# A change to a kernel

A Trainium2 kernel in Tile. Each change is traced through the code before it is run; then its result is given, and at the end why.

## The reference

~~~python
import math
import jax, jax.numpy as jnp
from jax import lax
import numpy as np
D_MODEL = 1024
BATCH = 1
SEQ = 1024
DEPTH = 1
MIX_WIDTH = D_MODEL
DIFF_WIDTH = MIX_WIDTH // 2
RET_WIDTH = MIX_WIDTH - DIFF_WIDTH
N_DIFF_HEADS = 4
DIFF_HEAD_DIM = DIFF_WIDTH // N_DIFF_HEADS // 2
DIFF_V_DIM = 2 * DIFF_HEAD_DIM
N_RET_HEADS = 4
RET_HEAD_DIM = RET_WIDTH // N_RET_HEADS
D_FF = 4 * D_MODEL
Q_BLOCK = 128
RET_CHUNK = 128
NORM_EPS = 1e-5
IN_WIDTH = 3 * DIFF_WIDTH + 4 * RET_WIDTH
kernel_name = "hybrid_diffattn_retention_block"
def rms_norm(x, g, eps=NORM_EPS):
    xf = x.astype(jnp.float32)
    y = xf * lax.rsqrt(jnp.mean(xf * xf, axis=-1, keepdims=True) + eps)
    return (y * g.astype(jnp.float32)).astype(x.dtype)
def alibi_slopes(n_heads):
    return jnp.exp2(-8.0 * jnp.arange(1, n_heads + 1, dtype=jnp.float32) / n_heads)
def diff_attention(q, k, v, lam):
    b, s = q.shape[0], q.shape[1]
    nb = s // Q_BLOCK
    scale = DIFF_HEAD_DIM ** -0.5
    slopes = alibi_slopes(N_DIFF_HEADS)
    kpos = jnp.arange(s, dtype=jnp.float32)
    qb = (q * scale).reshape(b, nb, Q_BLOCK, N_DIFF_HEADS, 2, DIFF_HEAD_DIM)
    qb = qb.transpose(1, 0, 3, 4, 2, 5)
    kt = k.transpose(0, 2, 3, 1, 4)
    vt = v.transpose(0, 2, 1, 3)
    def block(args):
        bi, qblk = args
        qpos = (bi * Q_BLOCK + jnp.arange(Q_BLOCK)).astype(jnp.float32)
        dist = qpos[:, None] - kpos[None, :]
        bias = jnp.where(dist >= 0, -slopes[:, None, None] * dist, -jnp.inf)
        scores = jnp.einsum('bhmqd,bhmkd->bhmqk', qblk, kt) + bias[None, :, None]
        p = jax.nn.softmax(scores, axis=-1)
        a = p[:, :, 0] - lam * p[:, :, 1]
        return jnp.einsum('bhqk,bhkv->bhqv', a, vt)
    out = lax.map(block, (jnp.arange(nb), qb))
    return out.transpose(1, 0, 3, 2, 4).reshape(b, s, N_DIFF_HEADS, DIFF_V_DIM)
def retention_chunkwise(q, k, v):
    b, s = q.shape[0], q.shape[1]
    C = RET_CHUNK
    nc = s // C
    log_g = jnp.log1p(-jnp.exp2(-5.0 - jnp.arange(N_RET_HEADS, dtype=jnp.float32)))
    i = jnp.arange(C, dtype=jnp.float32)
    rel = i[:, None] - i[None, :]
    d_intra = jnp.where(rel >= 0, jnp.exp(log_g[:, None, None] * jnp.maximum(rel, 0.0)), 0.0)
    q_decay = jnp.exp(log_g[:, None] * (i + 1.0))[None, :, :, None]
    k_decay = jnp.exp(log_g[:, None] * (C - 1.0 - i))[None, :, :, None]
    chunk_decay = jnp.exp(log_g * C)[None, :, None, None]
    k = k * (RET_HEAD_DIM ** -0.5)
    def to_chunks(t):
        return t.reshape(b, nc, C, N_RET_HEADS, t.shape[-1]).transpose(1, 0, 3, 2, 4)
    def step(state, inp):
        qc, kc, vc = inp
        intra = jnp.einsum('bhqd,bhkd->bhqk', qc, kc) * d_intra[None]
        o = (jnp.einsum('bhqk,bhkv->bhqv', intra, vc)
             + jnp.einsum('bhqd,bhdv->bhqv', qc, state) * q_decay)
        state = state * chunk_decay + jnp.einsum('bhkd,bhkv->bhdv', kc * k_decay, vc)
        return state, o
    state0 = jnp.zeros((b, N_RET_HEADS, RET_HEAD_DIM, RET_HEAD_DIM), jnp.float32)
    _, o = lax.scan(step, state0, (to_chunks(q), to_chunks(k), to_chunks(v)))
    return o.transpose(1, 0, 3, 2, 4).reshape(b, s, N_RET_HEADS, RET_HEAD_DIM)
def setup_inputs(seed: int = 0) -> dict:
    key = jax.random.key(seed)
    ks = jax.random.split(key, 16)
    f32 = jnp.float32
    def nrm(k, shape, scale):
        return jax.random.normal(k, shape, f32) * scale
    return {
        "x": nrm(ks[0], (BATCH, SEQ, D_MODEL), 1.0),
        "norm1_g": 1.0 + nrm(ks[1], (DEPTH, D_MODEL), 0.02),
        "w_in": nrm(ks[2], (DEPTH, D_MODEL, IN_WIDTH), D_MODEL ** -0.5),
        "lambda_q1": nrm(ks[3], (DEPTH, DIFF_HEAD_DIM), 0.1),
        "lambda_k1": nrm(ks[4], (DEPTH, DIFF_HEAD_DIM), 0.1),
        "lambda_q2": nrm(ks[5], (DEPTH, DIFF_HEAD_DIM), 0.1),
        "lambda_k2": nrm(ks[6], (DEPTH, DIFF_HEAD_DIM), 0.1),
        "diff_norm_g": 1.0 + nrm(ks[7], (DEPTH, DIFF_V_DIM), 0.02),
        "ret_norm_g": 1.0 + nrm(ks[8], (DEPTH, RET_WIDTH), 0.02),
        "w_out": nrm(ks[9], (DEPTH, MIX_WIDTH, D_MODEL), MIX_WIDTH ** -0.5),
        "norm2_g": 1.0 + nrm(ks[10], (DEPTH, D_MODEL), 0.02),
        "w_up": nrm(ks[11], (DEPTH, D_MODEL, D_FF), D_MODEL ** -0.5),
        "w_down": nrm(ks[12], (DEPTH, D_FF, D_MODEL), D_FF ** -0.5),
        "final_norm_g": 1.0 + nrm(ks[13], (D_MODEL,), 0.02),
    }
def reference(x, norm1_g, w_in, lambda_q1, lambda_k1, lambda_q2, lambda_k2,
              diff_norm_g, ret_norm_g, w_out, norm2_g, w_up, w_down, final_norm_g):
    b, s = x.shape[0], x.shape[1]
    f32 = jnp.float32
    splits = [DIFF_WIDTH, 2 * DIFF_WIDTH, 3 * DIFF_WIDTH,
              3 * DIFF_WIDTH + RET_WIDTH, 3 * DIFF_WIDTH + 2 * RET_WIDTH,
              3 * DIFF_WIDTH + 3 * RET_WIDTH]
    for l in range(DEPTH):
        lambda_init = 0.8 - 0.6 * math.exp(-0.3 * l)
        h = rms_norm(x, norm1_g[l])
        proj = jnp.einsum('bsd,de->bse', h, w_in[l]).astype(f32)
        dq, dk, dv, rq, rk, rv, rg = jnp.split(proj, splits, axis=-1)
        lam = (jnp.exp(jnp.sum(lambda_q1[l].astype(f32) * lambda_k1[l].astype(f32)))
               - jnp.exp(jnp.sum(lambda_q2[l].astype(f32) * lambda_k2[l].astype(f32)))
               + lambda_init)
        dq = dq.reshape(b, s, N_DIFF_HEADS, 2, DIFF_HEAD_DIM)
        dk = dk.reshape(b, s, N_DIFF_HEADS, 2, DIFF_HEAD_DIM)
        dv = dv.reshape(b, s, N_DIFF_HEADS, DIFF_V_DIM)
        a_out = diff_attention(dq, dk, dv, lam)
        a_out = rms_norm(a_out, diff_norm_g[l]) * (1.0 - lambda_init)
        a_out = a_out.reshape(b, s, DIFF_WIDTH)
        rq = rq.reshape(b, s, N_RET_HEADS, RET_HEAD_DIM)
        rk = rk.reshape(b, s, N_RET_HEADS, RET_HEAD_DIM)
        rv = rv.reshape(b, s, N_RET_HEADS, RET_HEAD_DIM)
        r_out = retention_chunkwise(rq, rk, rv)
        r_out = rms_norm(r_out, ret_norm_g[l].reshape(N_RET_HEADS, RET_HEAD_DIM))
        r_out = r_out.reshape(b, s, RET_WIDTH) * jax.nn.silu(rg)
        mix = jnp.concatenate([a_out, r_out], axis=-1).astype(x.dtype)
        x = x + jnp.einsum('bse,ed->bsd', mix, w_out[l])
        h2 = rms_norm(x, norm2_g[l])
        up = jnp.square(jax.nn.relu(jnp.einsum('bsd,df->bsf', h2, w_up[l])))
        x = x + jnp.einsum('bsf,fd->bsd', up, w_down[l])
    return rms_norm(x, final_norm_g)
_first_inputs = setup_inputs
def setup_inputs(seed=0):
    import zlib
    import numpy as np
    out = dict(_first_inputs(seed))
    spreads = {}
    factors = {'lambda_q1': 4.024,
     'lambda_k1': 2.917,
     'lambda_q2': 8.0,
     'diff_norm_g': 5.299,
     'ret_norm_g': 7.959,
     'norm2_g': 3.582,
     'final_norm_g': 2.733}
    for name, (base, spread) in spreads.items():
        noise = np.random.default_rng([zlib.crc32(name.encode()), seed]).standard_normal(out[name].shape)
        drawn = base * np.exp(spread * noise) if base else spread * noise
        out[name] = __import__('jax').numpy.asarray(drawn.astype(out[name].dtype))
    for name, factor in factors.items():
        out[name] = (out[name] * factor).astype(out[name].dtype)
    return out
_narrow_inputs = setup_inputs
def setup_inputs(seed=0):
    out = dict(_narrow_inputs(seed))
    wider = {'lambda_q2': 12.0, 'diff_norm_g': 3.99, 'ret_norm_g': 4.05, 'final_norm_g': 3.07}
    for name, times in wider.items():
        mean = out[name].mean()
        out[name] = (mean + times * (out[name] - mean)).astype(out[name].dtype)
    return out
_drawn_inputs = setup_inputs
def setup_inputs(seed=0):
    import zlib
    import numpy as np
    out = dict(_drawn_inputs(seed))
    spreads = {}
    factors = {'lambda_q2': 8.0}
    for name, (base, spread) in spreads.items():
        noise = np.random.default_rng([zlib.crc32(name.encode()), seed]).standard_normal(out[name].shape)
        drawn = base * np.exp(spread * noise) if base else spread * noise
        out[name] = __import__('jax').numpy.asarray(drawn.astype(out[name].dtype))
    for name, factor in factors.items():
        out[name] = (out[name] * factor).astype(out[name].dtype)
    return out
~~~

## The kernel

This version passes the check below. Parts that the changes do not touch are left out, as marked.

~~~python
import math
from contextlib import ExitStack
import numpy as np
import concourse.bass as bass
import concourse.tile as tile
from concourse import mybir
from concourse._compat import with_exitstack
F32 = mybir.dt.float32
F32R = mybir.dt.float32r
AF = mybir.ActivationFunctionType
ALU = mybir.AluOpType
P = 128
S = 1024
D = 1024
NB = S // P
KC = D // P
DFF = 4096
NFU = DFF // P
NH = 4
EPS = 1e-5
LAMBDA_INIT = 0.8 - 0.6 * math.exp(-0.3 * 0)
MASKED = -1.0e30
WARM = 10
SLOTS = {"x": 16, "raw": 5, "pair": 12, "m": 5, "p": 4, "tab": 2}
# ... lines 25 to 40 left out
):
    nc = tc.nc
    PSUM = bass.MemoryType.PSUM
    const = ctx.enter_context(tc.tile_pool(name="const", bufs=1))
    small = ctx.enter_context(tc.tile_pool(name="small", bufs=3))
    dram = ctx.enter_context(tc.tile_pool(name="dram", bufs=1, space=bass.MemoryType.DRAM))
    wst = ctx.enter_context(tc.tile_pool(name="wst", bufs=1))
    big = ctx.enter_context(tc.tile_pool(name="big", bufs=1))
    psU = ctx.enter_context(tc.tile_pool(name="psU", bufs=2, space=PSUM))
    psS = ctx.enter_context(tc.tile_pool(name="psS", bufs=2, space=PSUM))
    psT = ctx.enter_context(tc.tile_pool(name="psT", bufs=2, space=PSUM))
    def f(t):
        return t.bitcast(F32)
    def slot(tag, name, shape=(P, 1024), dt=F32):
        return big.tile(list(shape), dt, tag=tag, name=name, bufs=SLOTS[tag])
    def tiny(name, n=1):
        return small.tile([P, n], F32, name=name, tag=f"t{n}", bufs=12 if n < 4 else 6)
    def bank(name):
        return psU.tile([P, 512], F32, tag="u", name=name)
    def banks(name):
        return psS.tile([P, S], F32, tag="s", name=name)
    def tbank(name):
        return psT.tile([P, 512], F32, tag="t", name=name)
    def half(i):
        return slice(i * 512, i * 512 + 512)
    def blk(i):
        return slice(i * P, i * P + P)
    def split(hi, lo, src, lo_eng=None):
        nc.scalar.activation(hi, src, AF.Copy)
        (lo_eng or nc.vector).tensor_tensor(lo, src, f(hi), op=ALU.subtract)
    def weight_tiles(name, pool=None):
        raw = None
        if pool is None:
            raw = wst.tile([P, 1024], F32, tag="wraw", name=f"{name}_raw", bufs=2)
            hi = wst.tile([P, 1024], F32R, tag="whi", name=f"{name}_hi", bufs=2)
            lo = wst.tile([P, 1024], F32R, tag="wlo", name=f"{name}_lo", bufs=2)
        else:
            hi, lo = (slot(pool[i], f"{name}_{i}", dt=F32R) for i in range(2))
        return raw, hi, lo
    def weight(src, name, pool=None):
        raw, hi, lo = weight_tiles(name, pool)
        dst = raw if len(src.shape) == 2 else raw.rearrange("p (a b) -> p a b", a=src.shape[1])
        nc.sync.dma_start(dst, src)
        split(hi, lo, raw)
        return hi, lo
    def rsqrt_mean(dst, ssum, n, tmp):
        nc.vector.tensor_scalar(tmp, ssum, 1.0 / n, EPS, op0=ALU.mult, op1=ALU.add)
        nc.gpsimd.tensor_tensor(dst, tmp, nhalf[:, : dst.shape[-1]], op=ALU.pow)
    gains_sb = const.tile([P, 24], F32, name="gains_sb")
    nc.sync.dma_start(gains_sb, gains)
    g1 = gains_sb[:, 0:8]
    dng = const.tile([P, 1], F32, name="dng")
    nc.vector.tensor_scalar(dng, gains_sb[:, 8:9], 1.0 - LAMBDA_INIT, None, op0=ALU.mult)
    rng = gains_sb[:, 9:13]
    g2c = gains_sb[:, 13:21]
    ident = const.tile([P, P], F32, name="ident")
    maskM = const.tile([P, P], F32, name="maskM")
    ones = const.tile([P, P], F32, name="ones")
    nc.gpsimd.memset(ones, 1.0)
    nhalf = const.tile([P, NB], F32, name="nhalf")
    nc.gpsimd.memset(nhalf, -0.5)
    warm = tbank("warm")
    for i in range(WARM):
        nc.tensor.matmul(warm[:, blk(0)], ones, ones, start=True, stop=True)
    xg_hi = [slot("x", f"xg_hi{c}", dt=F32R) for c in range(KC)]
    xg_lo = [slot("x", f"xg_lo{c}", dt=F32R) for c in range(KC)]
    x_raw = [slot("pair", f"xTraw{c}") for c in range(KC)]
    w_units = {u: weight_tiles(f"w_in{u}") for u in (0, 4)}
    w_units[8] = (slot("raw", "w_in8_raw"),) + weight_tiles("w_in8", ("p", "p"))[1:]
    def load_x(c, lo_=0, n=S):
        cs = slice(lo_, lo_ + n)
        raw, hi, lo = x_raw[c][:, cs], xg_hi[c][:, cs], xg_lo[c][:, cs]
        nc.sync.dma_start(raw, xT[blk(c), cs])
        nc.scalar.activation(hi, raw, AF.Copy, scale=g1[:, c : c + 1])
        nc.vector.scalar_tensor_tensor(
            lo, raw, g1[:, c : c + 1], f(hi), op0=ALU.mult, op1=ALU.subtract
        )
    def load_w(u, i):
        ws_ = slice(i * 256, i * 256 + 256)
        raw, hi, lo = (t[:, ws_] for t in w_units[u])
        nc.sync.dma_start(raw, w_in[u, :, ws_])
        split(hi, lo, raw, nc.gpsimd)
    load_w(0, 0)
    load_x(0, 0, 512)
# ... lines 125 to 130 left out
        load_w(4, i)
        load_w(8, i)
        load_x(2 * i)
        load_x(2 * i + 1)
    w_units = {u: w_units[u][1:] for u in w_units}
    nc.sync.dma_start(ident, consts[:, 1152:1280])
    ss1 = const.tile([P, NB], F32, name="ss1")
    rstd1 = const.tile([P, NB], F32, name="rstd1")
    rstdB = slot("tab", "rstdB")
    for b in range(NB):
        xb = slot("pair", f"xb{b}")
        nc.sync.dma_start(xb, x[blk(b), :])
        nc.scalar.activation(xb, xb, AF.Square, accum_out=ss1[:, b : b + 1])
    for hf in range(2):
        ts = slice(hf * 4, hf * 4 + 4)
        rsqrt_mean(rstd1[:, ts], ss1[:, ts], D, tiny("ms", 4))
        diag = slot("pair", f"diag{hf}", (P, 4, P))
        for i in range(4):
            b = hf * 4 + i
            nc.vector.tensor_scalar(diag[:, i, :], ident, rstd1[:, b : b + 1], None, op0=ALU.mult)
        pb = tbank(f"rstdB_ps{hf}")
        nc.tensor.matmul(pb, ones, diag.rearrange("p a b -> p (a b)"), start=True, stop=True)
        nc.scalar.activation(rstdB[:, half(hf)], pb, AF.Copy)
    tabD = slot("tab", "tabD")
    nc.sync.dma_start(tabD, consts[:, 0:1024])
    nc.sync.dma_start(maskM, consts[:, 1024:1152])
    lv = slot("p", "lv", (P, 4, 64))
    nc.sync.dma_start(lv, lam_vecs.partition_broadcast(P))
    ld = const.tile([P, 2], F32, name="ld")
    lj = slot("p", "lj", (P, 64))
    for i in range(2):
        nc.vector.tensor_tensor_reduce(
            lj, lv[:, 2 * i, :], lv[:, 2 * i + 1, :], 1.0, 0.0, ALU.mult, ALU.add, ld[:, i : i + 1]
        )
    le = const.tile([P, 2], F32, name="le")
    nc.scalar.activation(le, ld, AF.Exp)
    neglam = const.tile([P, 1], F32, name="neglam")
    nc.vector.tensor_tensor(neglam, le[:, 1:2], le[:, 0:1], op=ALU.subtract)
    nc.vector.tensor_scalar(neglam, neglam, -LAMBDA_INIT, None, op0=ALU.add)
    def proj_matmuls(ps, w, hf, c):
        whi, wlo = w
        for a, r, first, last in (
            (whi, xg_hi, c == 0, False),
            (whi, xg_lo, False, False),
            (wlo, xg_hi, False, c == KC - 1),
        ):
            nc.tensor.matmul(ps, a[:, blk(c)], r[c][:, half(hf)], start=first, stop=last)
    def evacuate(dst, ps, tab, scale):
        if scale is None:
            nc.vector.tensor_tensor(dst, ps, tab, op=ALU.mult)
        else:
            nc.vector.scalar_tensor_tensor(dst, ps, scale, tab, op0=ALU.mult, op1=ALU.mult)
    def unit(u, dst, key, row=None, scale=None):
        w = weight(w_in[u], f"w_in{u}")
        t = slot("raw", f"proj{u}")
        tab = rstdB
        if row is not None:
            tab = t
            nc.sync.dma_start(t, decay[row : row + 1, :].partition_broadcast(P))
            nc.vector.tensor_tensor(t, t, rstdB, op=ALU.mult)
        for hf in range(2):
# ... lines 192 to 200 left out
    def q_scale(h):
        return 2.0 ** (8.0 * (h + 1) / NH) / 8.0
    raws = [dict() for _ in range(2 * NH)]
    def projections():
        for h in range(1, NH):
            yield from unit(h, raws[h], "q", scale=q_scale(h))
            yield from unit(4 + h, raws[h], "k")
            yield from unit(8 + h, raws[h], "v")
        for h in range(NH):
            d = raws[NH + h]
            yield from unit(16 + h, d, "k", row=4 + h)
            yield from unit(12 + h, d, "q", row=h)
            yield from unit(20 + h, d, "v")
            yield from unit(24 + h, d, "g")
    def pair(src, name):
        hi, lo = slot("pair", f"{name}_hi", dt=F32R), slot("pair", f"{name}_lo", dt=F32R)
        split(hi, lo, src)
        return hi, lo
    def to_tokens(src, hi_of, lo_of, name):
        for g in range(2):
            pt = tbank(f"{name}_tr{g}")
            for i in range(4):
                nc.tensor.transpose(pt[:, blk(i)], src[:, blk(g * 4 + i)], ident)
            p4 = pt.rearrange("p (a b) -> p a b", a=4)
            nc.scalar.activation(hi_of(g), p4, AF.Copy)
            nc.vector.tensor_tensor(lo_of(g), p4, f(hi_of(g)), op=ALU.subtract)
    def values(src, name):
        vs = [slot("pair", f"{name}_{g}", (P, 4, 2, P), F32R) for g in range(2)]
        to_tokens(src, lambda g: vs[g][:, :, 0, :], lambda g: vs[g][:, :, 1, :], name)
        return lambda j: vs[j // 4][:, j % 4, :, :].rearrange("p a b -> p (a b)")
    def attention(h, mix):
# ... lines 232 to 239 left out
        for hf in range(2):
# ... lines 241 to 254 left out
        ss = tiny("ass", NB)
        rstd = tiny("arstd", NB)
        def scores(t):
            L = (t + 1) * P
# ... lines 259 to 269 left out
            for m in range(2):
# ... lines 271 to 276 left out
                nc.scalar.activation(
                    sb[:, :L], sb[:, :L], AF.Exp, bias=mx[:, m : m + 1], scale=-1.0,
                    accum_out=sm[:, m : m + 1],
                )
                pm.append(sb)
            rs = tiny("rs", 2)
            nc.vector.reciprocal(rs, sm)
            cc = tiny("cc")
            nc.vector.tensor_scalar(
                cc, rs[:, 1:2], sm[:, 0:1], neglam, op0=ALU.mult, op1=ALU.mult
            )
            nc.vector.scalar_tensor_tensor(
                pm[0][:, :L], pm[1][:, :L], cc, pm[0][:, :L], op0=ALU.mult, op1=ALU.add
            )
            return pm[0], rs
        def to_keys(t, A):
            parts = []
            for g0 in range(0, t + 1, 4):
                n = min(4, t + 1 - g0)
                pt = tbank(f"at{h}_{t}_{g0}")
                for i in range(n):
                    nc.tensor.transpose(pt[:, blk(i)], A[:, blk(g0 + i)], ident)
                a2 = slot("pair", f"a{h}_{t}_{g0}", (P, 2, 512), F32R)
                ahi, alo = a2[:, 0, : n * P], a2[:, 1, : n * P]
                nc.scalar.activation(ahi, pt[:, : n * P], AF.Copy)
                nc.vector.tensor_tensor(alo, pt[:, : n * P], f(ahi), op=ALU.subtract)
                parts += [(ahi[:, blk(i)], alo[:, blk(i)]) for i in range(n)]
            return parts
        def weighted(t, parts, rs):
            po = tbank(f"av{h}_{t}")
            for j, (ahi, alo) in enumerate(parts):
                nc.tensor.matmul(po[:, :256], ahi, v(j), start=(j == 0), stop=False)
                nc.tensor.matmul(po[:, :256], alo, v(j), start=False, stop=(j == t))
            o1 = small.tile([P, P], F32, name="o1", tag="o", bufs=2)
            nc.scalar.activation(o1, po[:, P:256], AF.Copy, scale=rs[:, 0:1])
            nc.vector.scalar_tensor_tensor(
                o[:, t, :], po[:, 0:P], rs[:, 0:1], o1, op0=ALU.mult, op1=ALU.add
            )
            oj = small.tile([P, P], F32, name="oj", tag="oj", bufs=1)
            nc.scalar.activation(oj, o[:, t, :], AF.Square, accum_out=ss[:, t : t + 1])
        def finish(g):
            gs = slice(g * 4, g * 4 + 4)
            rsqrt_mean(rstd[:, gs], ss[:, gs], P, tiny("ams", 4))
            pt = tbank(f"amt{h}_{g}")
            for i in range(4):
                t = g * 4 + i
                nc.scalar.activation(o[:, t, :], o[:, t, :], AF.Copy, scale=rstd[:, t : t + 1])
                nc.tensor.transpose(pt[:, blk(i)], o[:, t, :], ident)
            nc.scalar.activation(mix[:, half(g)], pt, AF.Copy, scale=dng)
        yield 3
        ahead = scores(0)
        yield 2
        for n in range(len(late)):
            late.pop(0)()
        for t in range(NB):
            A, rs = ahead
            if t + 1 < NB:
                ahead = scores(t + 1)
            parts = to_keys(t, A)
            yield 1.4
            weighted(t, parts, rs)
            if t == 5:
                finish(0)
            yield 1.2
        late.append(lambda: finish(1))
    def retention(h, mix):
        d = raws[NH + h]
        kt = d.pop("k")
        khi, klo = pair(kt, f"k_r{h}")
        qt = d.pop("q")
        qs = [slot("pair", f"q_r{h}_{g}", (P, 4, 2, P), F32R) for g in range(2)]
        for g in range(2):
            q4 = qt[:, half(g)].rearrange("p (a b) -> p a b", a=4)
            split(qs[g][:, :, 0, :], qs[g][:, :, 1, :], q4)
        kd = [slot("pair", f"kd{h}_{i}", (P, NB, P), F32R) for i in range(2)]
        to_tokens(
            kt,
# ... lines 354 to 362 left out
        nc.scalar.activation(sg, gt, AF.Sigmoid)
        nc.vector.tensor_tensor(gt, gt, sg, op=ALU.mult)
        o = slot("m", f"ro{h}", (P, NB, P))
        ss = tiny("rss", NB)
        rstd = tiny("rrstd", NB)
        pst = banks(f"state{h}")
        def steps():
            st = None
            step = 0
            for g in range(2):
                ps = banks(f"rs{h}_{g}")
                for i in range(4):
                    c = g * 4 + i
                    q2 = qs[g][:, i, :, :].rearrange("p a b -> p (a b)")
                    o2 = i * 256
                    nc.tensor.matmul(
                        ps[:, o2 : o2 + 256], khi[:, blk(c)], q2, start=(i % 2 == 0), stop=False,
                        skip_group_check=True,
                    )
                    nc.tensor.matmul(
                        ps[:, o2 : o2 + P], klo[:, blk(c)], q2[:, :P], start=False, stop=True,
                        skip_group_check=True,
                    )
                p4 = ps.rearrange("p (a t b) -> p a t b", a=4, t=2)
                w = slot("tab", f"rw{h}_{g}", (P, 4, P))
                nc.scalar.activation(w, p4[:, :, 1, :], AF.Copy)
                nc.vector.tensor_tensor(w, p4[:, :, 0, :], w, op=ALU.add)
                nc.vector.tensor_tensor(
                    w, w, maskM.unsqueeze(1).to_broadcast([P, 4, P]), op=ALU.mult
                )
                a2 = slot("pair", f"ra{h}_{g}", (P, 2, 512), F32R)
                ahi, alo = a2[:, 0, :], a2[:, 1, :]
                split(ahi, alo, w.rearrange("p a b -> p (a b)"))
                yield step
                step += 1
                for i in range(4):
                    c = g * 4 + i
                    po = tbank(f"rp{h}_{c}")[:, :256]
                    if c:
                        for a in range(2):
                            nc.tensor.matmul(po, qs[g][:, i, a, :], st, start=(a == 0), stop=False)
                    nc.tensor.matmul(po, ahi[:, blk(i)], v(c), start=(c == 0), stop=False)
                    nc.tensor.matmul(po, alo[:, blk(i)], v(c), start=False, stop=True)
                    if c < NB - 1:
                        for a in range(2):
                            nc.tensor.matmul(
                                pst[:, :256], kd[a][:, c, :], v(c),
                                start=(c == 0 and a == 0), stop=(a == 1), skip_group_check=True,
                            )
                        s1 = small.tile([P, P], F32, name="s1", tag="s1", bufs=1)
                        nc.scalar.activation(s1, pst[:, P:256], AF.Copy)
                        nc.vector.tensor_tensor(s1, pst[:, :P], s1, op=ALU.add)
                        st = small.tile([P, 256], F32R, name="st", bufs=2, tag="st")
                        split(st[:, :P], st[:, P:], s1)
                    o1 = small.tile([P, P], F32, name="o1", tag="o", bufs=2)
                    nc.scalar.activation(o1, po[:, P:256], AF.Copy)
                    nc.vector.tensor_tensor(o[:, c, :], po[:, 0:P], o1, op=ALU.add)
                    oj = small.tile([P, P], F32, name="oj", tag="oj", bufs=1)
                    nc.scalar.activation(oj, o[:, c, :], AF.Square, accum_out=ss[:, c : c + 1])
                    yield step
                    step += 1
        def finish(g):
            gs = slice(g * 4, g * 4 + 4)
            rsqrt_mean(rstd[:, gs], ss[:, gs], P, tiny("rms", 4))
            pt2 = tbank(f"rmt{h}_{g}")
            for i in range(4):
                c = g * 4 + i
                nc.scalar.activation(o[:, c, :], o[:, c, :], AF.Copy, scale=rstd[:, c : c + 1])
                nc.tensor.transpose(pt2[:, blk(i)], o[:, c, :], ident)
            nc.vector.scalar_tensor_tensor(
                mix[:, half(g)], pt2, rng[:, h : h + 1], gt[:, half(g)], op0=ALU.mult, op1=ALU.mult
            )
        for step in steps():
            yield 3 if step in (0, 5) else 2.25
            if step == 0:
                for n in range(len(late)):
                    late.pop(0)()
            if step == 6:
                finish(0)
        if h < NH - 1:
            late.append(lambda: finish(1))
        else:
            finish(1)
    mixes = {}
    mix_parts = {}
    x1 = {}
    def out_pass(th, ch):
        two = banks(f"op{th}{ch}")
        ps = [two[:, half(0)], two[:, half(1)], bank(f"op{th}{ch}_2"), bank(f"op{th}{ch}_3")]
        for hd in range(2 * NH):
            if hd % 2 == 0:
                src = w_out[hd * P : hd * P + 256, half(ch)].rearrange("(i p) c -> p i c", p=P)
                whi, wlo = weight(src, f"w_out{th}{ch}{hd}")
            if ch == 0:
                m2 = slot("x", f"mx{hd}_{th}", (P, 2, 512), F32R)
                split(m2[:, 0, :], m2[:, 1, :], mixes[hd][:, half(th)])
                mix_parts[hd, th] = (m2[:, 0, :], m2[:, 1, :])
            mhi, mlo = mix_parts[hd, th]
            ws_ = half(hd % 2)
            for b in range(4):
                for m, r, first, last in (
                    (mhi, whi, hd == 0, False),
                    (mlo, whi, False, False),
                    (mhi, wlo, False, hd == 2 * NH - 1),
                ):
                    nc.tensor.matmul(ps[b], m[:, blk(b)], r[:, ws_], start=first, stop=last)
            yield
        for b in range(4):
            xb = x1[th * 4 + b][:, half(ch)]
            nc.vector.tensor_tensor(xb, ps[b], xb, op=ALU.add)
    ps0 = {}
    for hf in range(2):
        ps0[8, hf] = bank(f"pj8_{hf}")
    for u in (0, 4):
        t = banks(f"pj{u}")
        ps0[u, 0], ps0[u, 1] = t[:, half(0)], t[:, half(1)]
    for c in range(KC):
        for u in (0, 4, 8):
            for hf in range(2):
                proj_matmuls(ps0[u, hf], w_units[u], hf, c)
    for u, key, scale in ((0, "q", q_scale(0)), (4, "k", None), (8, "v", None)):
        t = slot("raw", f"proj{u}")
        for hf in range(2):
# ... lines 486 to 488 left out
    def fill(n=1):
        for _ in range(n):
            next(filler, None)
    def need(h, keys):
        while not all(k in raws[h] for k in keys):
            next(filler)
    late = []
    owed = 8
    def run(chain, rate=1):
        nonlocal owed
        for eighths in chain:
            owed += eighths * rate
            if owed >= 1:
                fill(int(owed))
                owed -= int(owed)
# ... lines 504 to 507 left out
    for h in range(NH):
        need(NH + h, "qkvg")
        mixes[NH + h] = slot("p", f"mix{NH + h}")
        if h == NH - 1:
# ... lines 512 to 514 left out
            run(retention(h, mixes[NH + h]), 0.25)
        else:
            run(retention(h, mixes[NH + h]))
    for b in range(NB):
        x1[b] = slot("raw" if b < 4 else "pair", f"x1_{b}")
        nc.sync.dma_start(x1[b], x[blk(b), :])
    fill(100)
    ss2 = const.tile([P, 2, NB], F32, name="ss2")
    r2 = const.tile([P, NB], F32, name="r2")
    x1_dram = [dram.tile([P, D], F32, name=f"x1d{b}", tag=f"x1d{b}", bufs=1) for b in range(NB)]
    hf32, hops = {}, {}
    def squares(th, ch):
        for b in range(th * 4, th * 4 + 4):
            junk = slot("tab", f"sq2_{b}_{ch}", (P, 512))
            nc.scalar.activation(
                junk, x1[b][:, half(ch)], AF.Square, accum_out=ss2[:, ch, b : b + 1]
            )
    def h_operand(name, src2, tag):
        hi = slot(tag, f"h{name}_hi", (P, 2, 512), F32R)
        lo = slot(tag, f"h{name}_lo", (P, 2, 512), F32R)
        split(hi, lo, src2)
        return hi, lo
    def second_norm(th):
        ts = slice(th * 4, th * 4 + 4)
        nc.vector.tensor_tensor(ss2[:, 0, ts], ss2[:, 0, ts], ss2[:, 1, ts], op=ALU.add)
        rsqrt_mean(r2[:, ts], ss2[:, 0, ts], D, tiny("n2", 4))
        xn = []
        for b in range(th * 4, th * 4 + 4):
            t = slot("pair" if th == 0 else "m" if b < 6 else "p", f"xn{b}")
            if th == 0 or b % 2:
                nc.vector.tensor_scalar(t, x1[b], r2[:, b : b + 1], None, op0=ALU.mult)
            else:
                nc.scalar.activation(t, x1[b], AF.Copy, scale=r2[:, b : b + 1])
            nc.sync.dma_start(x1_dram[b], x1[b])
            xn.append(t)
        yield
        for kk in range(2):
            for cp in range(2):
                tag = ("m" if kk == 0 else "p") if th else "tab" if kk and cp else "pair"
                t2 = slot(tag, f"hf{th}{kk}{cp}", (P, 2, 512))
                for i in range(2):
                    c = kk * 4 + cp * 2 + i
                    pt = tbank(f"hT{th}_{c}")
                    for j in range(4):
                        nc.tensor.transpose(pt[:, blk(j)], xn[j][:, blk(c)], ident)
                    nc.scalar.activation(t2[:, i, :], pt, AF.Copy, scale=g2c[:, c : c + 1])
                    if i == 0:
                        yield
                hf32[kk, th, cp] = t2
                if th == 0:
                    hops[f"B{kk + 1}1", cp] = h_operand(f"B{kk + 1}1_{cp}", t2, "x")
                yield
    def h_sum(key):
        for cp in range(2):
            b11, b21 = hf32[0, 0, cp], hf32[1, 0, cp]
            b12, b22 = hf32[0, 1, cp], hf32[1, 1, cp]
            dst, a, b, tag = {
                "T1": (b11, b12, b11, "pair"),
                "T2": (b11, b22, b11, "x"),
                "T3": (b12, b22, b12, "pair"),
                "T4": (b21, b21, b11, "pair"),
            }[key]
            nc.vector.tensor_tensor(dst, a, b, op=ALU.subtract)
            hops[key, cp] = h_operand(f"{key}_{cp}", dst, tag)
    NP = NFU // 2
    U_KEYS = ("A11", "S1", "S2", "S4", "S3", "A12", "A22")
    u_dram = {
        (k, g): dram.tile([P, 2, 512], F32, name=f"ud_{k}_{g}", tag=f"ud_{k}_{g}", bufs=1)
# ... lines 583 to 585 left out
    def w_ops(p):
        def factors(name, tags):
            return [
                slot(t, f"{name}{n}{p}", dt=F32R)
                if t in SLOTS
                else wst.tile([P, 1024], F32R, tag=t, name=f"{name}{n}{p}", bufs=2)
                for n, t in zip(("hi", "lo"), tags)
            ]
# ... lines 594 to 622 left out
        yield
    def up_product(ps, a, bname, first=True, chunks=range(4)):
        ahi, alo = a
        for c in chunks:
            bhi, blo = (t[:, c % 2, :] for t in hops[bname, c // 2])
            for l, r, f_, s_ in (
                (ahi, bhi, c == 0, False),
                (ahi, blo, False, False),
                (alo, bhi, False, c == 3),
            ):
                nc.tensor.matmul(
                    ps, l[:, blk(c)], r, start=first and f_, stop=s_, skip_group_check=True
                )
    up_state = {}
    def up_begin(p):
        gen = w_ops(p)
        return gen, next(gen)
    def up_head(p, begun=None):
        gen, ops = begun or up_begin(p)
        X = bank(f"upX{p}")
        YW = banks(f"upYW{p}")
        Y, W = YW[:, half(0)], YW[:, half(1)]
# ... lines 645 to 656 left out
        yield
    def up_middle(p, summed=False):
        gen, ops, X, W, sc, ca = up_state[p]
        if not summed:
# ... lines 661 to 671 left out
        yield
    def store(key, p, src):
        nc.sync.dma_start(u_dram[key, p // 2][:, p % 2, :], src)
    def relu2(t):
        nc.scalar.activation(t, t, AF.Relu)
        nc.scalar.activation(t, t, AF.Square)
    def up_tail(p):
        gen, ops, X, W, sc, ca = up_state.pop(p)
        Z = tbank(f"upZ{p}")
# ... lines 681 to 706 left out
        def load(k, n):
            t = slot("raw", f"dw{key}{g}{k}{n}", (P, 2, 512))
            nc.sync.dma_start(t, w_down[k, n, g].rearrange("p (a b) -> p a b", a=2))
            return t
# ... lines 711 to 734 left out
    def down_ops(akey, bkey, g):
        tag = ("whi", "wlo", "whi", "wlo", "wraw", "wraw")[n_down[0] % 6]
        n_down[0] += 1
        a = wst.tile([P, 2, 512], F32, tag=tag, name=f"da{akey}{g}", bufs=2)
        nc.sync.dma_start(a, u_dram[akey, g])
        ops = []
        for n, src in (("a", a), ("b", down_right(bkey, g))):
            hi = slot("x", f"d{n}hi{akey}{g}", (P, 2, 512), F32R)
            lo = slot("x", f"d{n}lo{akey}{g}", (P, 2, 512), F32R)
            split(hi, lo, src)
            ops += [hi, lo]
        return ops
    def down_matmuls(ps, ops, b, first, last):
        ahi, alo, bhi, blo = ops
        for j in range(2):
            for l, r, f_, s_ in (
                (ahi, bhi, j == 0, False),
                (ahi, blo, False, False),
                (alo, bhi, False, j == 1),
            ):
                nc.tensor.matmul(
                    ps, l[:, j, blk(b)], r[:, j, :],
                    start=first and f_, stop=last and s_, skip_group_check=True,
                )
    def add_to(b, hf, ps):
        xb = x1[b][:, half(hf)]
        nc.vector.tensor_tensor(xb, ps, xb, op=ALU.add)
    final = {}
    def half_square(b, hf):
        y = final[b][0] if b in final else slot("pair", f"y{b}")
        part = tiny("sf")
        nc.scalar.activation(y[:, half(hf)], x1[b][:, half(hf)], AF.Square, accum_out=part)
        return y, part
    def final_begin(b):
        y, part = half_square(b, 1)
        mean = tiny("mf")
        nc.vector.tensor_scalar(mean, part, 1.0 / D, EPS, op0=ALU.mult, op1=ALU.add)
        xb = x1[b][:, half(1)]
        nc.vector.tensor_tensor(xb, xb, gfB[:, half(1)], op=ALU.mult)
        final[b] = y, mean
    def final_end(b):
        y, part = half_square(b, 0)
        mean, rf = final.pop(b)[1], tiny("rf")
        nc.vector.tensor_scalar(mean, part, 1.0 / D, mean, op0=ALU.mult, op1=ALU.add)
        nc.gpsimd.tensor_tensor(rf, mean, nhalf[:, :1], op=ALU.pow)
        nc.scalar.activation(y[:, half(1)], x1[b][:, half(1)], AF.Copy, scale=rf)
        nc.sync.dma_start(out[blk(b), half(1)], y[:, half(1)])
        nc.vector.scalar_tensor_tensor(
            y[:, half(0)], x1[b][:, half(0)], rf, gfB[:, half(0)], op0=ALU.mult, op1=ALU.mult
        )
        nc.sync.dma_start(out[blk(b), half(0)], y[:, half(0)])
    for _ in out_pass(0, 1):
        pass
    squares(0, 0)
    squares(0, 1)
    filler = second_norm(0)
    for n, _ in enumerate(out_pass(1, 0)):
        if n not in (1, 2):
            fill()
    squares(1, 0)
    begun = [up_begin(0)]
    next(begun[0][0])
# ... lines 797 to 807 left out
    fill(100)
    first = [up_middle(p, True) for p in range(2)]
    for key in ("T1", "T2", "T3"):
        h_sum(key)
# ... lines 812 to 827 left out
    plan = (
        ("A11", "B11", "X", True, ((0, 0),)),
        ("S1", "T1", "Y", True, ((1, 1),)),
        ("S2", "T2", "X", False, ((0, 1),)),
        ("S4", "B22", "Y", False, ((0, 1),)),
        ("S3", "T3", "X", False, ((1, 0), (1, 1))),
        ("A12", "B21", "Y", True, ((0, 0),)),
        ("A22", "T4", "X", True, ((1, 0),)),
    )
    NG = NP // 2
    LAST = 4
    gfB = slot("tab", "gfB")
    nc.sync.dma_start(gfB, gf.partition_broadcast(P))
    ps = {}
    for i, (ak, bk, which, fresh, adds) in enumerate(plan):
        if fresh:
            if which == "X":
                t = [banks(f"dX{i}_{n}") for n in range(2)]
                ps[which] = [t[b // 2][:, half(b % 2)] for b in range(4)]
            else:
                ps[which] = [bank(f"dY{i}_0"), bank(f"dY{i}_1"), tbank(f"dY{i}_2"), tbank(f"dY{i}_3")]
        tail = i == len(plan) - 1
        kept = []
        for g in range(NG):
            ops = down_ops(ak, bk, g)
            if tail and g >= NG - LAST:
                kept.append((g, ops))
                continue
            for b in range(4):
                down_matmuls(ps[which][b], ops, b, fresh and g == 0, g == NG - 1)
            if i == 0 and g >= 2:
                for b in (g - 2,) if g < NG - 1 else range(g - 2, NB):
                    x1[b] = slot("m" if b < 5 else "p", f"x1r{b}")
                    nc.sync.dma_start(x1[b], x1_dram[b])
        for b in (0, 2, 1, 3):
            for g, ops in kept:
                down_matmuls(ps[which][b], ops, b, False, g == NG - 1)
            for th, hf in adds:
                add_to(th * 4 + b, hf, ps[which][b])
            if i == len(plan) - 3:
                final_begin(b)
            elif i == len(plan) - 2:
                final_end(b)
                final_begin(4 + b)
            elif tail:
                final_end(4 + b)
def _constants():
    i = np.arange(P)[:, None]
    c = np.arange(S)[None, :]
    dist = (c - (S - P) - i).astype(np.float64)
    tabD = np.where(dist <= 0, dist, MASKED)
    mask = (np.arange(P)[:, None] <= np.arange(P)[None, :]).astype(np.float64)
    consts = np.concatenate([tabD, mask, np.eye(P)], axis=1).astype(np.float32)
    log_g = np.log1p(-np.exp2(-5.0 - np.arange(NH, dtype=np.float64)))[:, None]
    pos = np.arange(S, dtype=np.float64)[None, :]
    decay = np.concatenate(
        [np.exp(log_g * pos), np.exp(-log_g * pos) * P**-0.5], axis=0
    ).astype(np.float32)
    return consts, decay
def _arrays(inputs):
    a = {k: np.asarray(v) for k, v in inputs.items()}
    x = a["x"][0]
    w_in = a["w_in"][0]
    nu = w_in.shape[1] // P
    def units(w):
        n = w.shape[1] // P
        return w.reshape(KC, P, n, P).transpose(2, 1, 0, 3).reshape(n, P, D)
    gains = np.zeros((P, 24), np.float32)
# ... lines 896 to 915 left out
def kernel(**inputs):
# ... lines 917 to 920 left out
    args = {
        k: nc.dram_tensor(f"in_{k}", v.shape, mybir.dt.from_np(v.dtype), kind="ExternalInput").ap()
        for k, v in arrays.items()
    }
    out = nc.dram_tensor("out_y", (S, D), F32, kind="ExternalOutput").ap()
# ... lines 926 to 930 left out
~~~

## The check

Each version is built for the chip and then run in the instruction-level simulator with its race detector on. The run must end, and the outputs must be finite and agree with the reference within bounds. A version can fail by a data race, a semaphore race, a deadlock, NaN or inf, wrong values, a read of memory that it has not written, or a refusal by the build. The simulator fills memory that was never written with NaN and refuses most reads of bytes that still belong to an earlier tile. Tile gives a tile its slot at its first write; tiles of one tag take their slots in the order in which the code first writes them, while other ready work may be reordered; a deadlock over slots is found when the kernel is built. The race detector takes semaphore waits and drains, with what follows from them, as order. Queue order serves between TensorE's matmuls and transposes, except in the row-tile case below; on another engine it does not order a compute instruction's write after an earlier compute instruction's read, whatever the distance. It also counts as data races, when nothing orders them, two engines on one PSUM bank and 32-partition quadrant, reads included; two matmuls from different row tiles of one tiling mode into one bank and quadrant; and two Pool instructions in which different Q7 cores both read or both write the same 16 partitions, the cores being counted from each operand's start partition. A wait on an engine's compute instruction covers its earlier compute instructions. Most reads of SBUF or PSUM bytes last written under another tensor's name are refused, padding included.

## Change 1, to the kernel above

~~~diff
--- before.py
+++ after.py
@@ -83,15 +83,20 @@
         nc.sync.dma_start(dst, src)
         split(hi, lo, raw)
         return hi, lo
-    def rsqrt_mean(dst, ssum, n, tmp):
-        nc.vector.tensor_scalar(tmp, ssum, 1.0 / n, EPS, op0=ALU.mult, op1=ALU.add)
-        nc.gpsimd.tensor_tensor(dst, tmp, nhalf[:, : dst.shape[-1]], op=ALU.pow)
+    def rsqrt(dst, ssum, eps):
+        nc.vector.tensor_scalar(dst, ssum, eps, None, op0=ALU.add)
+        nc.gpsimd.tensor_tensor(dst, dst, nhalf[:, : dst.shape[-1]], op=ALU.pow)
+    def mean_square(junk, src, accum):
+        nc.scalar.activation(junk, src, AF.Square, scale=D**-0.5, accum_out=accum)
     gains_sb = const.tile([P, 24], F32, name="gains_sb")
     nc.sync.dma_start(gains_sb, gains)
     g1 = gains_sb[:, 0:8]
     dng = const.tile([P, 1], F32, name="dng")
-    nc.vector.tensor_scalar(dng, gains_sb[:, 8:9], 1.0 - LAMBDA_INIT, None, op0=ALU.mult)
-    rng = gains_sb[:, 9:13]
+    nc.vector.tensor_scalar(
+        dng, gains_sb[:, 8:9], (1.0 - LAMBDA_INIT) * P**0.5, None, op0=ALU.mult
+    )
+    rng = const.tile([P, 4], F32, name="rng")
+    nc.vector.tensor_scalar(rng, gains_sb[:, 9:13], P**0.5, None, op0=ALU.mult)
     g2c = gains_sb[:, 13:21]
     ident = const.tile([P, P], F32, name="ident")
     maskM = const.tile([P, P], F32, name="maskM")
@@ -140,10 +145,10 @@
     for b in range(NB):
         xb = slot("pair", f"xb{b}")
         nc.sync.dma_start(xb, x[blk(b), :])
-        nc.scalar.activation(xb, xb, AF.Square, accum_out=ss1[:, b : b + 1])
+        mean_square(xb, xb, ss1[:, b : b + 1])
     for hf in range(2):
         ts = slice(hf * 4, hf * 4 + 4)
-        rsqrt_mean(rstd1[:, ts], ss1[:, ts], D, tiny("ms", 4))
+        rsqrt(rstd1[:, ts], ss1[:, ts], EPS)
         diag = slot("pair", f"diag{hf}", (P, 4, P))
         for i in range(4):
             b = hf * 4 + i
@@ -314,9 +319,9 @@
             )
             oj = small.tile([P, P], F32, name="oj", tag="oj", bufs=1)
             nc.scalar.activation(oj, o[:, t, :], AF.Square, accum_out=ss[:, t : t + 1])
+        def roots(n0, n1):
+            rsqrt(rstd[:, n0:n1], ss[:, n0:n1], P * EPS)
         def finish(g):
-            gs = slice(g * 4, g * 4 + 4)
-            rsqrt_mean(rstd[:, gs], ss[:, gs], P, tiny("ams", 4))
             pt = tbank(f"amt{h}_{g}")
             for i in range(4):
                 t = g * 4 + i
@@ -335,8 +340,14 @@
             parts = to_keys(t, A)
             yield 1.4
             weighted(t, parts, rs)
+            if t == 4:
+                roots(0, 4)
             if t == 5:
                 finish(0)
+            if t == 6:
+                roots(4, 7)
+            if t == 7:
+                roots(7, 8)
             yield 1.2
         late.append(lambda: finish(1))
     def retention(h, mix):
@@ -421,9 +432,9 @@
                     nc.scalar.activation(oj, o[:, c, :], AF.Square, accum_out=ss[:, c : c + 1])
                     yield step
                     step += 1
+        def roots(n0, n1):
+            rsqrt(rstd[:, n0:n1], ss[:, n0:n1], P * EPS)
         def finish(g):
-            gs = slice(g * 4, g * 4 + 4)
-            rsqrt_mean(rstd[:, gs], ss[:, gs], P, tiny("rms", 4))
             pt2 = tbank(f"rmt{h}_{g}")
             for i in range(4):
                 c = g * 4 + i
@@ -437,8 +448,14 @@
             if step == 0:
                 for n in range(len(late)):
                     late.pop(0)()
+            if step == 5:
+                roots(0, 4)
             if step == 6:
                 finish(0)
+            if step == 8:
+                roots(4, 7)
+            if step == 9:
+                roots(7, 8)
         if h < NH - 1:
             late.append(lambda: finish(1))
         else:
@@ -526,9 +543,7 @@
     def squares(th, ch):
         for b in range(th * 4, th * 4 + 4):
             junk = slot("tab", f"sq2_{b}_{ch}", (P, 512))
-            nc.scalar.activation(
-                junk, x1[b][:, half(ch)], AF.Square, accum_out=ss2[:, ch, b : b + 1]
-            )
+            mean_square(junk, x1[b][:, half(ch)], ss2[:, ch, b : b + 1])
     def h_operand(name, src2, tag):
         hi = slot(tag, f"h{name}_hi", (P, 2, 512), F32R)
         lo = slot(tag, f"h{name}_lo", (P, 2, 512), F32R)
@@ -537,7 +552,7 @@
     def second_norm(th):
         ts = slice(th * 4, th * 4 + 4)
         nc.vector.tensor_tensor(ss2[:, 0, ts], ss2[:, 0, ts], ss2[:, 1, ts], op=ALU.add)
-        rsqrt_mean(r2[:, ts], ss2[:, 0, ts], D, tiny("n2", 4))
+        rsqrt(r2[:, ts], ss2[:, 0, ts], EPS)
         xn = []
         for b in range(th * 4, th * 4 + 4):
             t = slot("pair" if th == 0 else "m" if b < 6 else "p", f"xn{b}")
@@ -759,29 +774,41 @@
     def add_to(b, hf, ps):
         xb = x1[b][:, half(hf)]
         nc.vector.tensor_tensor(xb, ps, xb, op=ALU.add)
+    def add_by_matmul(ps, src):
+        parts = slot("x", "addend", (P, 2, 512), F32R)
+        split(parts[:, 0, :], parts[:, 1, :], src)
+        one = slot("x", "one", (P, P), F32R)
+        nc.scalar.activation(one, ident, AF.Copy)
+        for i in range(2):
+            nc.tensor.matmul(ps, one, parts[:, i, :], start=False, stop=False, skip_group_check=True)
     final = {}
-    def half_square(b, hf):
+    def half_square(b, hf, src=None):
         y = final[b][0] if b in final else slot("pair", f"y{b}")
         part = tiny("sf")
-        nc.scalar.activation(y[:, half(hf)], x1[b][:, half(hf)], AF.Square, accum_out=part)
+        mean_square(y[:, half(hf)], x1[b][:, half(hf)] if src is None else src, part)
         return y, part
     def final_begin(b):
         y, part = half_square(b, 1)
         mean = tiny("mf")
-        nc.vector.tensor_scalar(mean, part, 1.0 / D, EPS, op0=ALU.mult, op1=ALU.add)
+        nc.vector.tensor_scalar(mean, part, EPS, None, op0=ALU.add)
         xb = x1[b][:, half(1)]
         nc.vector.tensor_tensor(xb, xb, gfB[:, half(1)], op=ALU.mult)
         final[b] = y, mean
-    def final_end(b):
-        y, part = half_square(b, 0)
+    def final_end(b, total=None):
+        y, part = half_square(b, 0, total)
         mean, rf = final.pop(b)[1], tiny("rf")
-        nc.vector.tensor_scalar(mean, part, 1.0 / D, mean, op0=ALU.mult, op1=ALU.add)
-        nc.gpsimd.tensor_tensor(rf, mean, nhalf[:, :1], op=ALU.pow)
+        left = x1[b][:, half(0)]
+        if total is not None:
+            nc.vector.tensor_tensor(left, total, gfB[:, half(0)], op=ALU.mult)
+        rsqrt(rf, part, mean)
         nc.scalar.activation(y[:, half(1)], x1[b][:, half(1)], AF.Copy, scale=rf)
-        nc.sync.dma_start(out[blk(b), half(1)], y[:, half(1)])
-        nc.vector.scalar_tensor_tensor(
-            y[:, half(0)], x1[b][:, half(0)], rf, gfB[:, half(0)], op0=ALU.mult, op1=ALU.mult
-        )
+        if total is None:
+            nc.vector.scalar_tensor_tensor(
+                y[:, half(0)], left, rf, gfB[:, half(0)], op0=ALU.mult, op1=ALU.mult
+            )
+        else:
+            nc.vector.tensor_scalar(y[:, half(0)], left, rf, None, op0=ALU.mult)
+        nc.scalar.dma_start(out[blk(b), half(1)], y[:, half(1)])
         nc.sync.dma_start(out[blk(b), half(0)], y[:, half(0)])
     for _ in out_pass(0, 1):
         pass
@@ -851,6 +878,8 @@
         for g in range(NG):
             ops = down_ops(ak, bk, g)
             if tail and g >= NG - LAST:
+                if not kept:
+                    add_by_matmul(ps[which][3], x1[NB - 1][:, half(0)])
                 kept.append((g, ops))
                 continue
             for b in range(4):
@@ -862,6 +891,9 @@
         for b in (0, 2, 1, 3):
             for g, ops in kept:
                 down_matmuls(ps[which][b], ops, b, False, g == NG - 1)
+            if tail and b == 3:
+                final_end(4 + b, ps[which][b])
+                continue
             for th, hf in adds:
                 add_to(th * 4 + b, hf, ps[which][b])
             if i == len(plan) - 3:
~~~

### Trace

1. The hunks in order.
   - `rsqrt_mean` becomes `rsqrt(dst, ssum, eps)`, in place on `dst`. `mean_square` squares with `scale=D**-0.5`. The `t4` temporaries go.
   - `dng` gains a factor `P**0.5`. `rng` becomes a const tile [P,4], also scaled.
   - First norm: `ss1` holds means.
   - Attention: `roots` at t = 4, 6, 7; `finish` loses its root.
   - Retention: the same at steps 5, 8, 9.
   - `squares` and `second_norm` use the new forms.
   - `add_by_matmul` takes two tiles of tag `x` and issues two matmuls into `ps[which][3]`.
   - `half_square` and `final_end` take a PSUM source, and one store moves to the ACT queue.
   - The tail loop calls them, and b = 3 skips `add_to`.

2. Scale arithmetic. D = 1024, so `D**-0.5` is 1/32 and exact. By the Trainium skill's account of ScalarE, an ACTIVATE applies scale before the function, so Square gives x²/1024 and the accumulator output sums that. `rsqrt(..., EPS)` then gives (mean + EPS)^-0.5. In `second_norm` the two half sums are each already divided by D, and they are added before the root. The final norm has `mean = part1 + EPS`, then `part0 + mean`, then the power. All agree with the reference.

3. Head norms. Their squares stay unscaled: `rsqrt(rstd, ss, P * EPS)` is (ss + 128·EPS)^-0.5, which is 128^-0.5 times the wanted root. `dng` and `rng` each carry 128^0.5, and both `finish` bodies multiply by them once. `rng` is written whole by VectorE from `gains_sb` before any head reads `rng[:, h : h + 1]`. The factor cancels.

4. Attention timing. Are the columns of `ss` written before each root? `weighted(t)` writes column t. At t = 4, columns 0..4 exist and `roots(0, 4)` reads 0..3. At t = 5, `finish(0)` reads `rstd` 0..3. At t = 6, `weighted(6)` has run, so `roots(4, 7)` reads 4, 5, 6. At t = 7 column 7 exists for `roots(7, 8)`. `finish(1)` is appended after the loop and reads 4..7. Every column has a writer, and each root call covers disjoint columns.

5. Retention timing. `steps` yields 0 before c = 0, then 1..4 after c = 0..3, 5 after the second group's score work, and 6..9 after c = 4..7. At step 5 columns 0..3 exist; at step 8 columns 4..6; at step 9 column 7. The body for step 9 runs before the loop ends, and `finish(1)` comes after. `finish(0)` at step 6 follows `roots(0, 4)`. Complete.

6. Operands of `rsqrt`. VectorE writes `dst`, then Pool raises it in place against `nhalf`. Widths are 4, 3 and 1, and `nhalf` has 8 columns. Every operand is in SBUF starting at partition 0, so each Pool core stays on its own partitions. For the last norm `eps` is `mean`, a [P,1] fp32 operand, which the Trainium skill's VectorE page allows as a scalar. Tile orders VectorE to Pool and Pool to ScalarE, because they access the same tile. The removed `tmp` carried only its own dependency, and `dst` now carries it.

7. Small-tile slots. `ass` and `arstd` share tag `t8` with 6 buffers. `arstd` is first written at t = 4 instead of 5, still after `ass`. One head's pair plus the next head's needs 4. Tag `t1` has 12: four or five live `mf` plus passing `sf` and `rf`. Neither runs short. The const growth is one tile of 16 bytes per partition, and `t4` loses its printed users.

8. The addend's value. In the tail i = 6, `fresh` X, adds ((1, 0)): for b = 3 the target is `x1[7]`, half 0. The earlier adds to that half were at i = 4 (S3). At i = 5, `final_begin(7)` alters only half 1. So `x1[NB - 1][:, half(0)]` is final when split. Identity transposed times hi, then times lo, adds hi + lo. `one` is an exact copy of `ident` in F32R, and both addend parts are written as F32R by `split`.

9. Accumulation state. g = 0 for b = 3 starts the group in bank `t[1][:, half(1)]`; g = 1, 2, 3 accumulate; then g = 4 calls `add_by_matmul` with `start=False`. The skill's PSUM page says a matmul without the first flag adds where the bits are set, and all 128 × 512 were set at g = 0. Kept matmuls g = 4..7 pass `fresh` False and therefore do not clear. No other output shares that bank. The sum is the whole product plus the addend, once, because `continue` skips `add_to`.

10. Slots of tag `x`: 16. Kept g = 4..7 use 4 each, all 16, and are held until b = 3. Does the addend close a cycle? First-write order is g4 (4), `addend`, `one`, g5 (4), g6 (4): 14 live. g7 needs 4 with 2 free, so two of its tiles need the slots of `addend` and `one`. Those are released after the two add matmuls, which need only g = 0..3's results on that bank and the splits; none needs a g7 tile. They stand before every kept matmul in the code. Were slots handed out strictly in rotation, g7 would get two of g4's slots.

11. That question is closed by the allocator: slots come from a pool of free ones. The printed kernel shows it too. Tag `tab` has 2 slots, `rstdB` lives while later projection units use it, and `rw{h}_{g}` tiles pass through the other slot. So `addend` and `one` free exactly the two required slots, and g7 proceeds. At 512 bytes `one` fits a 4096-byte slot.

12. `final_end(7, ps)`. ScalarE squares from PSUM into y half 0, and VectorE multiplies the same bank by `gfB`. Both follow the last kept matmul by data dependence. Could the two reads collide? The PSUM page makes reads from two engines a collision, but Tile serialises two engines on one bank within a tensor. b = 2's `add_to` uses the other bank of that tile. The multiply has one PSUM input, which is legal.

13. Writes there. `left` overwrites `x1[7]` half 0 after the split's ScalarE and VectorE reads; the ScalarE read is ordered by Tile's write-after-read tracking, as is the VectorE one. y half 0 gets the Square junk, then `left * rf`, another tracked overwrite. Half 1 of `x1` already carries `gfB`. `part` does not depend on `left`, so the square is of the unscaled sum.

14. The store on `nc.scalar` is HWDGE, allowed from ACT. It reads y half 1 after its ScalarE write, under Tile's wait. Its wait for that write is for an earlier instruction of that queue, so that wait makes no cycle. The two stores cover disjoint bytes of `out`.

15. Left-out lines in `attention`, `retention`, `scores` and the `up_*` functions cannot be judged; no printed line still calls `rsqrt_mean`. The riskiest new access is the pair of extra `x` tiles beside the 16 kept ones, closed by the add matmuls preceding the kept loop and freeing both slots. Second is the double PSUM read, closed by the same-bank ordering. No fault remains, so the forecast is a pass.

Verdict before the run: it passes the check (chance of passing: 85 in 100).

### Result

The version passed the check.

## Why change 1 passed

A near version produced NaN or inf:

~~~text
NonfiniteError: dt.float32@ca0_5436_set:[[1024, 128], [1, 1024]]_acted has 55727 nonfinite elements, 42.516326904296875%
~~~

From that version to this one:

~~~diff
--- before.py
+++ after.py
@@ -85,5 +85,6 @@
         return hi, lo
     def rsqrt(dst, ssum, eps):
-        nc.vector.tensor_scalar(dst, ssum, eps, -0.5, op0=ALU.add, op1=ALU.max)
+        nc.vector.tensor_scalar(dst, ssum, eps, None, op0=ALU.add)
+        nc.gpsimd.tensor_tensor(dst, dst, nhalf[:, : dst.shape[-1]], op=ALU.pow)
     def mean_square(junk, src, accum):
         nc.scalar.activation(junk, src, AF.Square, scale=D**-0.5, accum_out=accum)
@@ -102,4 +103,6 @@
     ones = const.tile([P, P], F32, name="ones")
     nc.gpsimd.memset(ones, 1.0)
+    nhalf = const.tile([P, NB], F32, name="nhalf")
+    nc.gpsimd.memset(nhalf, -0.5)
     warm = tbank("warm")
     for i in range(WARM):
@@ -317,7 +320,7 @@
             oj = small.tile([P, P], F32, name="oj", tag="oj", bufs=1)
             nc.scalar.activation(oj, o[:, t, :], AF.Square, accum_out=ss[:, t : t + 1])
+        def roots(n0, n1):
+            rsqrt(rstd[:, n0:n1], ss[:, n0:n1], P * EPS)
         def finish(g):
-            gs = slice(g * 4, g * 4 + 4)
-            rsqrt(rstd[:, gs], ss[:, gs], P * EPS)
             pt = tbank(f"amt{h}_{g}")
             for i in range(4):
@@ -338,6 +341,12 @@
             yield 1.4
             weighted(t, parts, rs)
+            if t == 4:
+                roots(0, 4)
             if t == 5:
                 finish(0)
+            if t == 6:
+                roots(4, 7)
+            if t == 7:
+                roots(7, 8)
             yield 1.2
         late.append(lambda: finish(1))
@@ -424,7 +433,7 @@
                     yield step
                     step += 1
+        def roots(n0, n1):
+            rsqrt(rstd[:, n0:n1], ss[:, n0:n1], P * EPS)
         def finish(g):
-            gs = slice(g * 4, g * 4 + 4)
-            rsqrt(rstd[:, gs], ss[:, gs], P * EPS)
             pt2 = tbank(f"rmt{h}_{g}")
             for i in range(4):
@@ -440,6 +449,12 @@
                 for n in range(len(late)):
                     late.pop(0)()
+            if step == 5:
+                roots(0, 4)
             if step == 6:
                 finish(0)
+            if step == 8:
+                roots(4, 7)
+            if step == 9:
+                roots(7, 8)
         if h < NH - 1:
             late.append(lambda: finish(1))
~~~

The place where the change could most easily have broken is the root itself: the change rewrites `rsqrt_mean` as `rsqrt` and feeds five printed call sites from it. It holds because `nc.gpsimd.tensor_tensor(dst, dst, nhalf[:, : dst.shape[-1]], op=ALU.pow)` follows the eps addition, and `nc.gpsimd.memset(nhalf, -0.5)` fills the exponent first.

The near version had no power and no `nhalf`. It also called `rsqrt` inside `finish`, which changes only when the columns are read, not their values. It ran `op1=ALU.max` against -0.5. A square plus eps is positive, so the max changes nothing and `dst` stays the mean or sum of squares. Each norm then multiplies by that instead of dividing by its root, so a norm's output goes roughly with the cube of its input, and the squared ReLU squares the second norm's result again. The message fits: 55727 of 131072 elements of a [128, 1024] float32 access are nonfinite, and the suffix `_acted` suggests an activation. Overflow to inf is the likely path; the message names the tile `ca0` but no line. The rule is from the code: the helper must return a reciprocal root.

The other real risk, 18 tiles of tag `x` on 16 slots, is kept safe because the two matmuls in `add_by_matmul` come before all kept matmuls and free `addend` and `one`. The near diff leaves those lines alike.

The trace in hindsight. Step 2 decided the norm arithmetic: `rsqrt(..., EPS)` gives the -0.5 power, which the near version lacked. Steps 3 to 5 close the head factor and the column timing, step 6 the operands, and steps 10 and 11 the slots: 4 + 2 + 4 + 4 = 14 live, 2 free, 4 needed by g7. Step 11 leans partly on the left-out lines of `unit` for the length of `rstdB`'s life; step 15 names other functions with left-out lines. The pass settles the slot question in the build and the two PSUM reads in the detector; a run on a chip is not run.

To carry over. When a normalisation helper is rewritten, follow the operation that forms the reciprocal root to every caller, and check that scale and eps changes cancel in each. A max in place of the power leaves the square, which can overflow downstream.
